# A change to a kernel

A Trainium2 kernel in Tile for eight cores. Each change is traced through the code before it is run; then its result is given, and at the end why.

## The inputs

From the reference program:

~~~python
D_MODEL = 1024
BATCH = 1
SEQ = 2048
DEPTH = 1
N_ATTN_HEADS = 4
ATTN_HEAD_DIM = 64
ATTN_V_DIM = 2 * ATTN_HEAD_DIM
ATTN_WIDTH = N_ATTN_HEADS * ATTN_V_DIM
LRU_WIDTH = D_MODEL - ATTN_WIDTH
LRU_BLOCKS = 8
LRU_BLOCK_DIM = LRU_WIDTH // LRU_BLOCKS
LRU_CONV_WIDTH = 4
LRU_CONV_LEFT = 2
LRU_C = 8.0
N_DIRECTIONS = 2
IN_WIDTH = 3 * ATTN_WIDTH + 2 * LRU_WIDTH
D_FF = 2816
FFN_CONV_WIDTH = 3
FFN_CONV_LEFT = (FFN_CONV_WIDTH - 1) // 2
Q_BLOCK = 128
NORM_EPS = 1e-6
kernel_name = "hymba_diffattn_rglru_convglu_encoder"
_drawn_inputs = setup_float32
def setup_float32(seed: int = 0) -> dict:
    key = jax.random.key(0)
    ks = jax.random.split(key, 24)
    f32 = jnp.float32
    def nrm(k, shape, scale):
        return jax.random.normal(k, shape, f32) * scale
    a0 = jax.random.uniform(ks[12], (DEPTH, N_DIRECTIONS, LRU_WIDTH), f32, 0.9, 0.999)
    s0 = a0 ** (1.0 / LRU_C)
    lru_lambda = jnp.log(s0) - jnp.log1p(-s0)
    return {
        "x": jax.random.normal(ks[0], (BATCH, SEQ, D_MODEL), f32),
        "attn_norm_g": 1.0 + nrm(ks[1], (DEPTH, D_MODEL), 0.02),
        "w_in": nrm(ks[2], (DEPTH, D_MODEL, IN_WIDTH), D_MODEL ** -0.5),
        "lambda_q1": nrm(ks[3], (DEPTH, ATTN_HEAD_DIM), 0.1),
        "lambda_k1": nrm(ks[4], (DEPTH, ATTN_HEAD_DIM), 0.1),
        "lambda_q2": nrm(ks[5], (DEPTH, ATTN_HEAD_DIM), 0.1),
        "lambda_k2": nrm(ks[6], (DEPTH, ATTN_HEAD_DIM), 0.1),
        "subln_g": 1.0 + nrm(ks[7], (DEPTH, ATTN_V_DIM), 0.02),
        "lru_conv_w": nrm(ks[8], (DEPTH, LRU_CONV_WIDTH, LRU_WIDTH), LRU_CONV_WIDTH ** -0.5),
        "lru_conv_b": nrm(ks[9], (DEPTH, LRU_WIDTH), 0.02),
        "lru_w_a": nrm(ks[10], (DEPTH, N_DIRECTIONS, LRU_BLOCKS, LRU_BLOCK_DIM, LRU_BLOCK_DIM), LRU_BLOCK_DIM ** -0.5),
        "lru_b_a": nrm(ks[11], (DEPTH, N_DIRECTIONS, LRU_WIDTH), 0.1),
        "lru_w_x": nrm(ks[13], (DEPTH, N_DIRECTIONS, LRU_BLOCKS, LRU_BLOCK_DIM, LRU_BLOCK_DIM), LRU_BLOCK_DIM ** -0.5),
        "lru_b_x": nrm(ks[14], (DEPTH, N_DIRECTIONS, LRU_WIDTH), 0.1),
        "lru_lambda": lru_lambda,
        "w_out": nrm(ks[15], (DEPTH, D_MODEL, D_MODEL), D_MODEL ** -0.5),
        "ffn_norm_g": 1.0 + nrm(ks[16], (DEPTH, D_MODEL), 0.02),
        "w_up": nrm(ks[17], (DEPTH, D_MODEL, 2 * D_FF), D_MODEL ** -0.5),
        "ffn_conv_w": nrm(ks[18], (DEPTH, FFN_CONV_WIDTH, 2 * D_FF), FFN_CONV_WIDTH ** -0.5),
        "ffn_conv_b": nrm(ks[19], (DEPTH, 2 * D_FF), 0.02),
        "w_down": nrm(ks[20], (DEPTH, D_FF, D_MODEL), D_FF ** -0.5),
        "final_norm_g": 1.0 + nrm(ks[21], (D_MODEL,), 0.02),
    }
def setup_float32(seed=0):
    import zlib
    import numpy as np
    out = dict(_drawn_inputs(seed))
    spreads = {}
    factors = {'lambda_q1': 3.932,
     'lambda_k1': 2.854,
     'lambda_q2': 8.0,
     'subln_g': 5.196,
     'lru_b_a': 5.804,
     'lru_b_x': 4.545,
     'ffn_norm_g': 4.282,
     'ffn_conv_b': 4.373,
     'final_norm_g': 2.746}
    for name, (base, spread) in spreads.items():
        noise = np.random.default_rng([zlib.crc32(name.encode()), seed]).standard_normal(out[name].shape)
        drawn = base * np.exp(spread * noise) if base else spread * noise
        out[name] = __import__('jax').numpy.asarray(drawn.astype(out[name].dtype))
    for name, factor in factors.items():
        out[name] = (out[name] * factor).astype(out[name].dtype)
    return out
def setup_inputs():
    return {k: jnp.asarray(v).astype(jnp.bfloat16) for k, v in setup_float32(0).items()}
~~~

## The kernel

This version passes the check below. Parts that the changes do not touch are left out, as marked.

~~~python
import numpy as np
import ml_dtypes
import concourse.bass as bass
import concourse.tile as tile
from concourse.kernels.custom_comms.operand import get_peer_info
from concourse.libnrt import ArmIdentity
from concourse import mybir
BF = mybir.dt.bfloat16
F32 = mybir.dt.float32
AF = mybir.ActivationFunctionType
ALU = mybir.AluOpType
AX = mybir.AxisListType
GROUPS = [list(range(8))]
EPS = 1e-6
D = 1024
S = 2048
DFF = 2816
KB = 1024
def input_shard_spec():
    ch = ("core_a", "core_b", "hbm")
    return {
        "x": (None, ch, None),
        "lru_conv_w": (None, None, ch),
        "lru_conv_b": (None, ch),
        "lru_w_a": (None, None, ch, None, None),
        "lru_b_a": (None, None, ch),
        "lru_w_x": (None, None, ch, None, None),
        "lru_b_x": (None, None, ch),
        "lru_lambda": (None, None, ch),
    }
# ... lines 31 to 34 left out
    one, zero = np.ones(S), np.zeros(S)
    aug = np.zeros((8, 3, 5, S), np.float32)
    corr = np.zeros((8, 128, 128), np.float32)
# ... lines 38 to 46 left out
        corr[r] = -2.0 * c * np.maximum(j - i, 0)
        sc[r] = [1.0 - r % 2, -(r % 2), 0.0 if r == 0 else 1.0, 0.0 if r == 7 else 1.0]
    return aug.astype(bf), corr.astype(bf), sc
def kernel(tc, ins, outs):
    nc = tc.nc
    with tc.tile_pool(name="sb", bufs=1) as sb, tc.tile_pool(
        name="ps", bufs=1, space=bass.MemoryType.PSUM
    ) as ps:
        ET = mybir.EngineType
        with tc.manual_schedule(engines={ET.PE, ET.Activation, ET.DVE, ET.Pool, ET.SP}):
            _body(tc, nc, ins, outs, sb, ps)
def _body(tc, nc, ins, outs, sb, ps):
    pe, act, dve, pool, sp = nc.tensor, nc.scalar, nc.vector, nc.gpsimd, nc.sync
    cnt = [0]
    def T(shape, dt, off, name):
        cnt[0] += 1
        n = f"{name}_{cnt[0]}"
        return sb.tile(shape, dt, offset=off, name=n, tag=n)
    def P(shape, bank, name, dt=F32):
        cnt[0] += 1
        n = f"{name}_{cnt[0]}"
        return ps.tile(shape, dt, offset=bank * 2048, name=n, tag=n)
    cur = [0]
    def C(shape, dt, name):
        size = int(np.prod(shape[1:])) * (2 if dt == BF else 4)
        size = (size + 31) // 32 * 32
        t = T(shape, dt, cur[0], name)
        cur[0] += size
        return t
# ... lines 76 to 81 left out
    rowmax_d = nc.dram_tensor("rowmax", [16, 128], BF)
    halo_d = nc.dram_tensor("halo_rows", [8, 2, D], BF)
    ident_t = C([128, 128], BF, "ident")
    corr_t = C([128, 128], BF, "corr")
    ident, corr = ident_t[:], corr_t[:]
    ident2t = C([128, 64], BF, "ident2t")
    eps = C([128, 2], F32, "eps")
# ... lines 89 to 93 left out
    gsub = C([128, 1], BF, "gsub")
    gsub32 = C([128, 1], F32, "gsub32")
    gfin = C([128, 512], BF, "gfin")
    cwr = C([44, 4, 128], BF, "cwr")
# ... lines 98 to 100 left out
    kk = C([128, 6], F32, "kk")
    wga = C([128, 2, 64], BF, "wga")
    wgx = C([128, 2, 64], BF, "wgx")
    dg = C([128, 2, 128], BF, "dg")
    lq = C([128, 4, 64], BF, "lq")
    lp = C([128, 2, 64], F32, "lp")
    ls = C([128, 4], F32, "ls")
    fac = C([128, 1], F32, "fac")
    ssq = C([128, 4], F32, "ssq")
    mhalf = C([128, 4], F32, "mhalf")
    half = C([128, 1], F32, "half")
    rs = C([128, 16], F32, "rs")
    rso = C([128, 8], F32, "rso")
    fss = C([128, 8], F32, "fss")
    ones2 = C([128, 2], BF, "ones2")
    nmx = C([128, 2], BF, "nmx")
    gd = C([1, 4], F32, "gd")
    flag = C([1, 1], mybir.dt.int32, "flag")
    mxb = C([128, 16], F32, "mxb")
    nmax = C([128, 16], BF, "nmax")
    nmaxT = C([16, 128], BF, "nmaxT")
    fin_ss = C([128, 8], F32, "fin_ss")
    hcol = C([128, 8, 2], BF, "hcol")
    O_WOUT = 9 * KB
    assert cur[0] <= O_WOUT, cur[0]
    O_WUP = O_WOUT + 16 * KB
    O_WDN = O_WUP + 88 * KB
    O_R = O_WDN + 44 * KB
    cur[0] = O_R
    rQ = C([128, 8, 512], BF, "rQ")
    QR = C([128, 8, 256], BF, "QR")
    V = C([128, 16, 129], BF, "V")
    O_PT = cur[0]
    cur[0] += 6 * KB
    oS = [C([128, 8, 128], BF, "oS") for _ in range(2)]
    O_CS = cur[0]
    cS = [C([128, 8, 128], BF, "cS") for _ in range(2)]
    yr = C([128, 4, 256], BF, "yr")
    O_YSD = cur[0]
# ... lines 140 to 144 left out
    O_TMP = cur[0]
# ... lines 146 to 158 left out
    act.dma_start(out=lpar[:, 7:8], in_=ins["lru_lambda"].rearrange("o d c -> (d c) o"))
    act.dma_start(out=ident, in_=id_d[:, :])
    for t in range(2):
        sp.dma_start(out=xm[:, t, :], in_=x[0, t * 128 : (t + 1) * 128, :])
    sp.dma_start(out=gatt[:], in_=ins["attn_norm_g"][0, :].rearrange("(k p) -> p k", p=128))
    def load_win(c0, n):
        sp.dma_start(
            out=win[:, :, c0 : c0 + n], in_=w_in[0, :, c0 : c0 + n].rearrange("(k p) c -> p k c", p=128)
        )
    for c0 in (1536, 1792, 2048, 2304):
        load_win(c0, 256)
    sp.dma_start(out=wga[0:64], in_=ins["lru_w_a"][0, :, 0].rearrange("d i j -> i d j"))
    sp.dma_start(out=wgx[64:128], in_=ins["lru_w_x"][0, :, 0].rearrange("d i j -> i d j"))
    for c0 in (0, 512):
        load_win(c0, 256)
    for i, nm in enumerate(("lambda_q1", "lambda_k1", "lambda_q2", "lambda_k2")):
        sp.dma_start(out=lq[:, i, :], in_=ins[nm][:, :].to_broadcast([128, 64]))
    for d in range(2):
        pool.dma_start(out=lpar[64 * d : 64 * d + 64, 0:4], in_=ins["lru_conv_w"][0].rearrange("t c -> c t"))
        pool.dma_start(out=lpar[64 * d : 64 * d + 64, 4:5], in_=ins["lru_conv_b"].rearrange("o c -> c o"))
    pool.dma_start(out=lpar[:, 5:6], in_=ins["lru_b_a"].rearrange("o d c -> (d c) o"))
    pool.dma_start(out=lpar[:, 6:7], in_=ins["lru_b_x"].rearrange("o d c -> (d c) o"))
    warm = T([128, 512], BF, O_TMP, "warm")
    dve.memset(warm[:], 0.0)
    dve.memset(eps[:, 0:1], EPS)
    dve.memset(mhalf[:], -0.5)
    dve.memset(half[:], 0.5)
    xr = T([128, S + 4], BF, O_WDN, "xr")
    dve.memset(xr[64:128, 0:1], 0.0)
    dve.memset(xr[64:128, S + 1 : S + 4], 0.0)
    dve.memset(rQ[64:128].bitcast(mybir.dt.uint32), 0)
    dve.memset(QR[64:128].bitcast(mybir.dt.uint32), 0)
    dve.memset(ones2[:], 0.0)
    dve.memset(ones2[0:64, 0:1], 1.0)
    dve.memset(ones2[64:128, 1:2], 1.0)
    def warmup(n, bank=7):
        pw = P([128, 512], bank, "pwarm")
        for _ in range(n):
            pe.matmul(pw[:], warm[:, 0:128], warm[:], start=True, stop=True)
    warmup(16)
    def rstd(ap, eps=EPS):
        if eps:
            pool.tensor_scalar(ap, ap, eps, None, ALU.add)
        pool.tensor_tensor(ap, ap, mhalf[:, 0 : ap.shape[1]], ALU.pow)
    act.activation(junk[:, 0, :], xm[:, 0, :], AF.Square, scale=D**-0.5, accum_out=ssq[:, 0:1])
    dve.tensor_tensor_reduce(
        junk[:, 1, :], xm[:, 1, :], xm[:, 1, :], 1.0 / D, EPS, ALU.mult, ALU.add, ssq[:, 1:2]
    )
    dve.tensor_copy(gatt32[:], gatt[:])
    rstd(ssq[:, 0:1])
    rstd(ssq[:, 1:2], 0.0)
    for t in range(2):
        dve.tensor_scalar(xs[:, t, :], xm[:, t, :], ssq[:, t : t + 1], None, ALU.mult)
    for t in range(2):
        tp = [P([128, 4, 128], 2 * t + e, "tp", BF) for e in range(2)]
        for e in range(2):
            for k in range(4):
                pe.transpose(tp[e][:, k, :], xs[:, t, (4 * e + k) * 128 : (4 * e + k + 1) * 128], ident)
        for k in range(4):
            for e in range(2):
                dst, g = hT[:, 4 * e + k, t * 128 : (t + 1) * 128], gatt32[:, 4 * e + k : 4 * e + k + 1]
                if e:
                    act.activation(dst, tp[e][:, k, :], AF.Copy, scale=g)
                else:
                    dve.tensor_scalar(dst, tp[e][:, k, :], g, None, ALU.mult)
    dve.tensor_copy(kk[:, 0:1], lpar[:, 7:8])
    act.activation(kk[:, 1:2], kk[:, 0:1], AF.Abs)
    act.activation(kk[:, 1:2], kk[:, 1:2], AF.Exp, scale=-1.0)
    act.activation(kk[:, 1:2], kk[:, 1:2], AF.Ln, bias=1.0)
    warmup(4)
    dve.memset(xr[0:64, 0:2], 0.0)
    dve.memset(xr[0:64, S + 2 : S + 4], 0.0)
    dve.memset(sV[:, :, :, 128:129], 1.0)
    dve.tensor_scalar(kk[:, 2:3], kk[:, 0:1], -1.0, 0.0, ALU.mult, ALU.max)
    dve.tensor_tensor(kk[:, 3:4], kk[:, 1:2], kk[:, 2:3], ALU.add)
    dve.tensor_scalar(kk[:, 4:5], kk[:, 3:4], -4.0, None, ALU.mult)
    dve.tensor_scalar(kk[:, 5:6], kk[:, 3:4], 4.0, None, ALU.mult)
    kneg, kpos = kk[:, 4:5], kk[:, 5:6]
    nbk = [0]
    def proj(c0, name):
        nbk[0] += 1
        pg = P([128, 256], 4 + nbk[0] % 4, name)
        for k in range(8):
            pe.matmul(pg[:], win[:, k, c0 : c0 + 128], hT[:, k, :], start=k == 0, stop=k == 7)
        return pg
    def proj_q(m):
        pg = proj(128 * m, "pq")
        for e in range(2):
            dve.tensor_copy(sQ[:, 2 * m + e, 0:256], pg[64 * e : 64 * e + 64, :])
    def proj_k(m):
        pg = proj(512 + 128 * m, "pk")
        for e in range(2):
            dst, src = sQ[:, 2 * m + e, 256:512], pg[64 * e : 64 * e + 64, :]
            if m == 3:
                dve.tensor_copy(dst, src)
            else:
                act.copy(dst, src)
    def proj_v(t, e, eng):
        pv = P([128, 2, 128], (0, 1, 6, 7)[2 * t + e], "pv")
        for k in range(8):
# ... lines 259 to 262 left out
        dst = sV[:, 4 * e : 4 * e + 4, t, 0:128].rearrange("p (i c) n -> p i c n", c=2)
        src = pv[:].rearrange("p i (o n) -> p i o n", o=1).to_broadcast([128, 2, 2, 128])
        if eng is act:
            act.copy(dst, src)
        else:
            dve.tensor_copy(dst, src)
    def alltoall(dst, src, pattern="R p S c -> S p R c", **kw):
        with tc.collective(replica_groups=GROUPS, shared_outs=[dst], sems=1) as cc:
            (recv,) = cc.sems
            cc.remote_dma_broadcast_einops(dst, src, remote_sem=recv, rearrange=pattern, **kw)
            cc.wait_inc(recv, 16, acquire=[dst])
    xcb = T([128, S], BF, O_WDN + 5 * KB, "xcb")
    th_i = T([128, S], BF, O_WDN + 17 * KB, "th_i")
# ... lines 276 to 279 left out
    def conv(c):
        px = P([128, 512], (0, 1, 7, 4)[c], "px")
        for t in range(2):
            o = c * 512 + 2 * t
            pe.matmul(px[:], dg[:, t, :], xr[:, o : o + 512], start=t == 0, stop=t == 1)
        dve.tensor_scalar(xcb[:, c * 512 : c * 512 + 512], px[:], lpar32[:, 4:5], None, ALU.add)
    def half(t, p):
        return t[:, p * 1024 : (p + 1) * 1024]
# ... lines 288 to 303 left out
    def gates_exp(p):
        act.activation(half(aa, p), prs[p], AF.Exp, bias=kneg, scale=kneg)
        act.activation(half(tau, p), prs[p], AF.Tanh, bias=kpos, scale=kpos)
    def gates_sq(p, eng):
        eng.tensor_tensor(half(uu, p), half(aa, p), half(aa, p), ALU.mult)
    def gates_x(p):
        dve.scalar_tensor_tensor(half(th_i, p), half(th_i, p), 1.0, half(xcb, p), ALU.add, ALU.mult)
    def gates_c2(p):
        dve.scalar_tensor_tensor(half(tau, p), half(uu, p), 1.0, half(tau, p), ALU.add, ALU.mult)
    def lru_sqrt():
        act.activation(tau[:], tau[:], AF.Sqrt, scale=0.25)
    def lru_u():
        for p in range(2):
            dve.tensor_tensor(half(uu, p), half(tau, p), half(th_i, p), ALU.mult)
# ... lines 318 to 322 left out
    for c0 in (256, 768):
# ... lines 324 to 346 left out
    for c0 in (1024, 1280):
# ... lines 348 to 387 left out
    dve.tensor_scalar(ls[:, 1:2], ls[:, 0:1], 0.2, None, ALU.add)
    dve.scalar_tensor_tensor(fac[:], ls[:, 1:2], sct[:, 1:2], sct[:, 0:1], ALU.mult, ALU.add)
    sp.dma_start(out=gffn[:], in_=ins["ffn_norm_g"][0, :].rearrange("(k p) -> p k", p=128))
    sp.dma_start(out=gsub[:], in_=ins["subln_g"].rearrange("o p -> p o"))
# ... lines 392 to 400 left out
    w_out = ins["w_out"]
    pool.tensor_copy(wout[0:1, 0, 0:1], V[0:1, 0, 0:1])
    for f in range(4):
        sp.dma_start(out=wout[:, f, :], in_=w_out[0, 128 * f : 128 * f + 128, :])
# ... lines 405 to 409 left out
    wup = [T([128, 2, 2 * DFF], BF, O_WUP + 22 * KB * q, "wup") for q in range(4)]
    wdn = [T([128, D], BF, O_WDN + 2 * KB * f, "wdn") for f in range(22)]
    def load_wup(i, after):
        k, h = i // 2, i % 2
        dst = wup[k // 2][:, k % 2, h * DFF : (h + 1) * DFF]
        pool.tensor_copy(dst[0:1, 0:1], after)
        sp.dma_start(out=dst, in_=ins["w_up"][0, k * 128 : k * 128 + 128, h * DFF : (h + 1) * DFF])
    def load_wdn(f, after):
        dst = wdn[f][:]
        pool.tensor_copy(dst[0:1, 0:1], after)
        sp.dma_start(out=dst, in_=ins["w_down"][0, f * 128 : f * 128 + 128, :])
    steps = [(par, hf, jp) for par in range(2) for hf in range(2) for jp in range(8)]
    pts, pos = {}, {}
    def scores(g, again=False, slot=None):
        par, hf, jp = steps[g]
        blocks = [par + 2 * (4 * hf + b) for b in range(4)]
        ts = slice(par * 128, par * 128 + 128)
        qv = [rQ[:, 4 * hf : 4 * hf + 4, ts], QR[:, 4 * hf : 4 * hf + 4, ts]]
        s = P([128, 2, 512], 4 * (1 - g % 2), "s")
        for jj in range(2):
            j = 2 * jp + jj
            kt = rQ[:, jp, 256 + jj * 128 : 384 + jj * 128]
            nr = sum(1 for b in blocks if b < j)
            dia = j in blocks
            if nr:
                pe.matmul(
                    s[:, jj, 0 : nr * 128], kt, qv[1][:, 0:nr, :], start=True, stop=True, skip_group_check=True
                )
            if nr < 4:
                pe.matmul(
                    s[:, jj, nr * 128 : 512], kt, qv[0][:, nr:4, :], start=True, stop=not dia,
                    skip_group_check=True,
                )
            if dia:
                pe.matmul(
                    s[:, jj, nr * 128 : nr * 128 + 128], ident, corr, start=False, stop=True,
                    skip_group_check=True,
                )
        pt = pts[g] if again else T([128, 2, 512], BF, O_PT + 2 * KB * (g % 3 if slot is None else slot), "pt")
        act.activation(pt[:], s[:], AF.Exp, scale=0.125)
        pts[g] = pt
    def pv(g):
        par, hf, jp = steps[g]
        if jp == 0 and g // 8 not in pos:
            pos[g // 8] = [P([128, 2, 129], 6 + b, "po") for b in range(2)]
        po = pos[g // 8]
        for b2 in range(2):
            for jj in range(2):
                j = 2 * jp + jj
                for e in range(2):
                    b = 2 * b2 + e
                    pe.matmul(
                        po[b2][:, e, :], pts[g][:, jj, b * 128 : (b + 1) * 128], V[:, j, :],
                        start=j == 0 and e == 0, stop=j == 15, skip_group_check=True,
                    )
        if jp == 7:
            g0 = (g // 8) * 4
            last = g == 31
            pc = T([128, 4, 129], F32, O_TMP, "pc")
            if not last:
                dve.tensor_copy(pc[:, 0:2, :], po[0][:])
                act.copy(pc[:, 2:4, :], po[1][:])
            for b in range(2):
                src = po[b] if last else pc[:, 2 * b : 2 * b + 2, :]
                r2 = rs[:, g0 + 2 * b : g0 + 2 * b + 2]
                dve.reciprocal(r2, src[:, :, 128:129])
                dve.tensor_scalar(r2, r2, fac[:, 0:1], None, ALU.mult)
                for e in range(2):
                    c = 2 * b + e
                    dve.tensor_scalar(
                        oS[par][:, 4 * hf + c, :], src[:, e, 0:128], rs[:, g0 + c : g0 + c + 1], None, ALU.mult
                    )
    WUP_STEPS = (0, 2, 3, 5, 6, 8, 9, 11, 17, 18, 20, 21, 23, 24, 26, 27)
    def attn(g0, g1, fill):
        for g in range(g0, g1):
            if g + 1 < 32:
                scores(g + 1)
            if g in WUP_STEPS:
                load_wup(WUP_STEPS.index(g), pts[g][0:1, 0, 0:1])
            pv(g)
            for fn in fill.get(g, ()):
                fn()
    def lru_scan(h):
        hs, order = slice(64 * h, 64 * h + 64), slice(None, None, -1 if h else 1)
        dve.tensor_tensor_scan(hh[hs, order], aa[hs, order], uu[hs, order], 0.0, ALU.mult, ALU.add)
    def lru_out(c):
        py = P([64, 2, 256], 2 + c % 2, "py")
        pe.matmul(py[:], ident2t[:], hh[:, c * 512 : (c + 1) * 512], start=True, stop=True)
        dve.tensor_tensor(
            ysd[:, 2 * c : 2 * c + 2, :], py[:], rG[:, 2 * c : 2 * c + 2, :], ALU.mult
        )
    def lru_send():
        alltoall(yr[:], ysd[:], "R (f p) S c -> S (R p) f c", sizes=dict(f=4))
    hfm = T([128, 8, 258], BF, O_YSD, "hfm")
    class Mix:
        def __init__(self, t):
            ob = O_WDN + 22 * KB + 7 * KB * t
            self.t = t
            self.od = T([128, 4, 128], BF, ob, "od")
            self.osq = T([128, 4, 128], BF, ob + KB, "osq")
            self.onT = T([128, 4, 128], BF, ob + 2 * KB, "onT")
            self.hs = T([128, D], BF, ob + 3 * KB, "hs")
            self.xq = T([128, D], BF, ob + 5 * KB, "xq")
        def a(self):
            t, od = self.t, self.od
            dve.tensor_tensor(od[:], cS[t][:, 0:8:2, :], cS[t][:, 1:8:2, :], ALU.add)
            self.ro = rso[:, 4 * t : 4 * t + 4]
            for h in range(4):
                if t == 0:
                    dve.tensor_tensor_reduce(
                        self.osq[:, h, :], od[:, h, :], od[:, h, :], 1.0 / 128, EPS, ALU.mult, ALU.add,
                        self.ro[:, h : h + 1],
                    )
                else:
                    act.activation(
                        self.osq[:, h, :], od[:, h, :], AF.Square, scale=128**-0.5, accum_out=self.ro[:, h : h + 1]
                    )
            rstd(self.ro, EPS * t)
        def b(self):
            od = self.od
            for h in range(4):
                dve.tensor_scalar(od[:, h, :], od[:, h, :], self.ro[:, h : h + 1], None, ALU.mult)
        def b2(self):
            od = self.od
            tq = P([128, 4, 128], 2, "tq", BF)
            for h in range(4):
                pe.transpose(tq[:, h, :], od[:, h, :], ident)
            if self.t == 0:
                dve.tensor_scalar(self.onT[:], tq[:], gsub32[:, 0:1], None, ALU.mult)
            else:
                act.activation(self.onT[:], tq[:], AF.Copy, scale=gsub32[:, 0:1])
        def c(self, i):
            t = self.t
            if i == 0:
                self.px2 = [P([128, 512], 2 + 4 * t + h, "px2") for h in range(2)]
            ts = slice(t * 128, (t + 1) * 128)
            h = i // 2
            for f in range(4 * (i % 2), 4 * (i % 2) + 4):
                lhs = yr[:, f, ts] if f < 4 else self.onT[:, f - 4, :]
                pe.matmul(
                    self.px2[h][:], lhs, wout[:, (f + 4) % 8, h * 512 : (h + 1) * 512], start=f == 0, stop=f == 7
                )
            if i % 2:
                hsl = slice(h * 512, (h + 1) * 512)
                dve.tensor_tensor(x2[:, t, hsl], self.px2[h][:], xm[:, t, hsl], ALU.add)
        def d(self):
            t = self.t
            self.ss = fss[:, t : t + 1]
            if t == 0:
                dve.tensor_tensor_reduce(
                    self.xq[:], x2[:, t, :], x2[:, t, :], 1.0 / D, EPS, ALU.mult, ALU.add, self.ss
                )
            else:
                act.activation(self.xq[:], x2[:, t, :], AF.Square, scale=D**-0.5, accum_out=self.ss)
            rstd(self.ss, EPS * t)
        def e(self):
            t, hs = self.t, self.hs
            if t == 0:
                dve.tensor_scalar(hs[:], x2[:, t, :], self.ss, None, ALU.mult)
            else:
                act.activation(hs[:], x2[:, t, :], AF.Copy, scale=self.ss)
        def f(self):
            tp = [P([128, 4, 128], 2 + e, "tpn", BF) for e in range(2)]
            for e in range(2):
                for k in range(4):
                    c = (4 * e + k) * 128
                    pe.transpose(tp[e][:, k, :], self.hs[:, c : c + 128], ident)
            for k in range(4):
                for e in range(2):
                    g, dst = gffn32[:, 4 * e + k : 4 * e + k + 1], hfm[:, 4 * e + k, 128 * self.t + 1 : 128 * self.t + 129]
                    if self.t and e:
                        act.activation(dst, tp[e][:, k, :], AF.Copy, scale=g)
                    else:
                        dve.tensor_scalar(dst, tp[e][:, k, :], g, None, ALU.mult)
    def ffn_params():
        pc = P([128, 4, 44], 3, "pc", BF)
        for i in range(4):
            pe.transpose(pc[:, i, :], cwr[:, i, :], ident[0:44, 0:44])
        dve.tensor_copy(cw32[:], pc[:])
        dve.tensor_copy(gffn32[:], gffn[:])
        dve.tensor_scalar(gsub32[:], gsub[:], 0.8, None, ALU.mult)
    def norms():
        pn = P([128, 16, 2], 2, "pn")
        for i in range(16):
            blk = sq[:, i // 4, (i % 4) * 128 : (i % 4) * 128 + 128]
            pe.matmul(pn[:, i, :], blk, ones2[:], start=True, stop=True, skip_group_check=True)
        pv4 = pn[:].rearrange("p (R s t) h -> p s R t h", s=2, t=2)
        for i in range(2):
            dve.tensor_reduce(nmx[:, i : i + 1], pv4[:, i], AX.XYZ, ALU.max)
    def bound():
        pm = P([1, 2, 128], 3, "pm")
        for i in range(2):
            pe.matmul(pm[:, i, :], nmx[:, i : i + 1], ident, start=True, stop=True, skip_group_check=True)
        dve.tensor_reduce(gd[:, 0:2], pm[:], AX.X, ALU.max)
        dve.tensor_tensor(gd[:, 2:3], gd[:, 0:1], gd[:, 1:2], ALU.mult)
        dve.tensor_scalar(flag[:], gd[:, 2:3], (60.0 * 8.0) ** 2, None, ALU.is_gt)
    def guard(g1):
        unsafe = nc.values_load(flag[:], min_val=0, max_val=1)
        with tc.If(unsafe > 0):
            for B in range(16):
                R, ts = B // 2, slice((B % 2) * 128, (B % 2) * 128 + 128)
                pr = P([128, 4, 512], 0, "prow")
                for b in range(4):
                    n = min(max(B + 1 - 4 * b, 0), 4)
                    for q, j0, j1 in ((rQ, 4 * b, 4 * b + n), (QR, 4 * b + n, 4 * b + 4)):
                        if j1 > j0:
                            spans = []
                            while j0 < j1:
                                e = j0 + 1 if j0 % 2 or j1 - j0 == 1 else j1 - (j1 - j0) % 2
                                spans.append((j0, e))
                                j0 = e
                            for k0, k1 in spans:
                                kt = (
                                    rQ[:, k0 // 2 : k1 // 2, 256:512]
                                    if k1 - k0 > 1
                                    else rQ[:, k0 // 2, 256 + (k0 % 2) * 128 : 384 + (k0 % 2) * 128]
                                )
                                dia = k0 <= B < k1
                                pe.matmul(
                                    pr[:, b, (k0 - 4 * b) * 128 : (k1 - 4 * b) * 128], q[:, R, ts], kt,
                                    start=True, stop=not dia, skip_group_check=True,
                                )
                                if dia:
                                    o = (B - 4 * b) * 128
                                    pe.matmul(
                                        pr[:, b, o : o + 128], corr, ident, start=False, stop=True,
                                        skip_group_check=True,
                                    )
                dve.tensor_reduce(mxb[:, B : B + 1], pr[:], AX.XY, ALU.max)
            dve.tensor_scalar(nmax[:], mxb[:], -1.0, None, ALU.mult)
            pT = P([16, 128], 0, "pT", BF)
            pe.transpose(pT[:], nmax[:], ident)
            dve.tensor_copy(nmaxT[:], pT[:])
            pool.dma_start(out=rowmax_d[:, :], in_=nmaxT[:])
            for row in (rQ[68:69, :, 0:256], QR[68:69, :, :]):
                pool.dma_start(out=row, in_=rowmax_d[:, :].rearrange("(o R a) q -> o R (a q)", o=1, a=2))
            for g in range(g1):
                scores(g, slot=(g1 + 1 + g % 2) % 3)
                pv(g)
            scores(g1, again=True)
    scores(0)
    fill = {0: [norms], 1: [bound], 2: [lambda: guard(3), lambda: gates_x(1), lru_u, lambda: lru_scan(0)], 8: [lambda: lru_scan(1)], 12: [lambda: lru_out(0), lambda: lru_out(1)], 13: [lambda: lru_out(2), lambda: lru_out(3)],
            14: [lru_send], 15: [ffn_params]}
    attn(0, 16, fill)
    alltoall(cS[0][:], oS[0][:])
    m0, m1 = Mix(0), Mix(1)
    attn(16, 32, {18: [m0.a], 19: [m0.b], 20: [m0.b2], 22: [lambda: m0.c(0)], 23: [lambda: m0.c(1)], 24: [lambda: m0.c(2)],
                  25: [lambda: m0.c(3)], 26: [m0.d], 28: [m0.e], 29: [m0.f]})
    alltoall(cS[1][:], oS[1][:])
    act.activation(fss[:, 6:7], eps[:, 0:1], AF.Gelu_apprx_tanh)
    NE = 18
    gt = T([128, 22, 256], BF, O_R, "gt")
    hf2 = T([128, 8, 134], BF, O_R + 43 * KB // 2, "hf2")
    nfb = [0]
    def up(f0, f1, src, dsts, fill):
        n = src.shape[2]
        m = n - 2
        wide = n > 256
        prev = None
        def finish(f, ac, gl):
            act.activation(gl[:, 0:m], ac[:, 0, 0:m], AF.Gelu_apprx_tanh)
            for (a, b), o in dsts:
                pool.tensor_tensor(gt[:, f, o : o + b - a], gl[:, a:b], ac[:, 1, a:b], ALU.mult)
        for f in range(f0, f1):
            nfb[0] += 1
            i = nfb[0] % 4
            if wide:
                pu = [P([128, n], (0, 4, 6, 2)[i] + h, "pu") for h in range(2)]
            else:
                pb = P([128, 2, n], (0, 1, 4, 5)[i], "pu")
                pu = [pb[:, h, :] for h in range(2)]
            ac = T([128, 2, 256], F32, O_R + 11 * KB + 2560 * i, "ac")
            gl = T([128, 256], BF, O_R + 13 * KB + 2560 * i, "gl")
            fis = (f, f + 22)
            for half, fi in enumerate(fis):
                for k in range(8):
                    pe.matmul(
                        pu[half][:, 0:n], wup[k // 2][:, k % 2, fi * 128 : (fi + 1) * 128], src[:, k, :],
                        start=k == 0, stop=k == 7,
                    )
            for half, fi in enumerate(fis):
                act.activation(
                    ac[:, half, 0:m], pu[half][:, 1 : m + 1], AF.Identity,
                    bias=cw32[:, 3, fi : fi + 1], scale=cw32[:, 1, fi : fi + 1],
                )
            for tap in (0, 2):
                for half, fi in enumerate(fis):
                    dve.scalar_tensor_tensor(
                        ac[:, half, 0:m], pu[half][:, tap : tap + m], cw32[:, tap, fi : fi + 1], ac[:, half, 0:m],
                        ALU.mult, ALU.add,
                    )
            if prev:
                finish(*prev)
            prev = (f, ac, gl)
            for fn in fill.get(f, ()):
                fn()
        finish(*prev)
    def halo():
        with tc.collective(replica_groups=GROUPS, shared_outs=[halo_d[:, :, :]], sems=2) as cc:
            for i, src in enumerate((m0.hs[0:1, :], m1.hs[127:128, :])):
                cc.remote_dma_broadcast_einops(
                    halo_d[:, i, :], src, remote_sem=cc.sems[i], repeat="R p c -> S (R p) c"
                )
                cc.wait_inc(cc.sems[i], 16, acquire=[halo_d[:, i, :]])
        with nc.allow_non_contiguous_dma(reason="halo"):
            for i, off in ((0, 7), (1, 1)):
                sp.dma_start(
                    out=hcol[:, :, i],
                    in_=halo_d[bass.ds((pid + off) % 8, 1), 1 - i, :].rearrange("o (k p) -> p (o k)", p=128),
                )
    def halo_in():
        for i, col in ((0, 0), (1, 257)):
            dve.scalar_tensor_tensor(
                hfm[:, :, col], hcol[:, :, i], sct[:, 2 + i : 3 + i], gffn32[:], ALU.mult, ALU.mult
            )
    def wd(f0, f1):
        def run():
            for f in range(f0, f1):
                load_wdn(f, hfm[0:1, 0, 257:258] if f >= 11 else cS[1][0:1, 0, 0:1])
        return run
    up(0, NE, hfm[:, :, 1:129], [((0, 126), 1)],
       {1: [m1.a, lambda: m1.c(0)], 2: [lambda: m1.c(2)], 3: [m1.b], 5: [wd(0, 3)], 6: [m1.b2, wd(3, 6)],
        8: [lambda: m1.c(1), lambda: m1.c(3)], 9: [m1.d, wd(6, 11)], 10: [m1.e, halo], 12: [m1.f], 14: [halo_in]})
    pool.tensor_copy(hf2[:, :, 0:3], hfm[:, :, 0:3])
    pool.tensor_copy(hf2[:, :, 3:134], hfm[:, :, 127:258])
    up(NE, 22, hfm, [((0, 256), 0)], {NE: [wd(11, 22)]})
    up(0, NE, hf2, [((3, 132), 127), ((0, 1), 0)], {})
    by_logical = {}
    for k in range(128):
        a = ArmIdentity(k, n=128)
        by_logical[a.logical] = a.pa
    def route(logical):
        info = get_peer_info(by_logical[logical], by_logical[logical - logical % 8])
        return info.peer_pid, info.peer_routing_id, info.peer_dma_mask
    TILES = ((1, 0), (1, 1), (0, 0), (0, 1))
    ev = [T([128, 8, 512], BF, O_WUP + (24 + 8 * i) * KB, "ev") for i in range(4)]
    x2s = [T([128, 512], F32, O_R + (24 + 2 * i) * KB, "x2s") for i in range(4)]
    for i, (t, q) in enumerate(TILES):
        for h in range(2):
            sp.dma_start(
                out=x2s[i][64 * h : 64 * h + 64, :], in_=x2[64 * q : 64 * q + 64, t, 512 * h : 512 * h + 512]
            )
    pair = T([128, 2, 64], F32, O_TMP, "pair")
    for h in range(2):
        dve.tensor_copy(pair[:, h, :], ident2t[:])
    with tc.collective(replica_groups=GROUPS, shared_outs=[e[:] for e in ev], sems=8) as cc:
        cc.wait_entry_barrier(synchronizes=[])
        def finish(i):
            t, q = TILES[i]
            last = i == 3
            xg, fin, fs = parts[i]
            pss = P([128, 1], (0, 4, 1, 5)[i], "pss")
            pe.matmul(pss[:], pair[:].rearrange("p h m -> p (h m)"), fs[:, 0:1], start=True, stop=True)
            dve.tensor_scalar(fs[:, 1:2], pss[:], EPS, None, ALU.add)
            rstd(fs[:, 1:2], 0.0)
            dve.tensor_scalar(fin[:], xg[:], fs[:, 1:2], None, ALU.mult)
            rows = outs[0][0].rearrange("(r t q p) (h n) -> t q h p r n", r=8, t=2, q=2, h=2)[t][q]
            queues = (sp, act) if last else (sp, sp)
            engines = [mybir.EngineType.Pool, mybir.EngineType.SP] + [mybir.EngineType.Activation] * last
            for arm in tc.SwitchCoreId(engines, n=128):
                r = arm.logical % 8
# ... lines 771 to 808 left out
~~~

## The check

Each version is built for the chip and then run in the instruction-level simulator with its race detector on. The run must end, and the outputs must be finite and agree with the reference within bounds. A version can fail by a data race, a semaphore race, a deadlock, NaN or inf, wrong values, a read of memory that it has not written, or a refusal by the build. The simulator fills memory that was never written with NaN and refuses most reads of bytes that still belong to an earlier tile. Tile gives a tile its slot at its first write; tiles of one tag take their slots in the order in which the code first writes them, while other ready work may be reordered; a deadlock over slots is found when the kernel is built.

## Change 1, to the kernel above

~~~diff
--- before.py
+++ after.py
@@ -113,6 +113,7 @@
     rso = C([128, 8], F32, "rso")
     fss = C([128, 8], F32, "fss")
     ones2 = C([128, 2], BF, "ones2")
+    ones = C([128, 128], BF, "ones")
     nmx = C([128, 2], BF, "nmx")
     gd = C([1, 4], F32, "gd")
     flag = C([1, 1], mybir.dt.int32, "flag")
@@ -188,6 +189,7 @@
     dve.memset(xr[64:128, S + 1 : S + 4], 0.0)
     dve.memset(rQ[64:128].bitcast(mybir.dt.uint32), 0)
     dve.memset(QR[64:128].bitcast(mybir.dt.uint32), 0)
+    dve.memset(ones[:], 1.0)
     dve.memset(ones2[:], 0.0)
     dve.memset(ones2[0:64, 0:1], 1.0)
     dve.memset(ones2[64:128, 1:2], 1.0)
@@ -445,47 +447,61 @@
                     s[:, jj, nr * 128 : nr * 128 + 128], ident, corr, start=False, stop=True,
                     skip_group_check=True,
                 )
-        pt = pts[g] if again else T([128, 2, 512], BF, O_PT + 2 * KB * (g % 3 if slot is None else slot), "pt")
+        if not again:
+            i = g % 4 if slot is None else slot
+            pts[g] = T([128, 2, 512], BF, O_PT + 2 * KB * i if i < 3 else O_WDN + 38 * KB, "pt")
+        pt = pts[g]
         act.activation(pt[:], s[:], AF.Exp, scale=0.125)
-        pts[g] = pt
+    acc = T([128, 1024], F32, O_WDN + 40 * KB, "acc")
+    accb = T([128, 1024], BF, O_CS + 2 * KB, "accb")
+    sums = {}
     def pv(g):
         par, hf, jp = steps[g]
-        if jp == 0 and g // 8 not in pos:
-            pos[g // 8] = [P([128, 2, 129], 6 + b, "po") for b in range(2)]
-        po = pos[g // 8]
-        for b2 in range(2):
+        q = g // 8
+        if q not in pos:
+            pos[q] = P([128, 512], 6 + q % 2, "po")
+            if q == 0:
+                sums[q] = P([128, 512], 3, "psum")
+        for jj in range(2):
+            pe.matmul(
+                pos[q][:], V[:, 2 * jp + jj, 0:128], pts[g][:, jj, :], start=jp == 0 and jj == 0,
+                stop=jp == 7 and jj == 1, skip_group_check=True,
+            )
+        if q == 0:
             for jj in range(2):
-                j = 2 * jp + jj
-                for e in range(2):
-                    b = 2 * b2 + e
-                    pe.matmul(
-                        po[b2][:, e, :], pts[g][:, jj, b * 128 : (b + 1) * 128], V[:, j, :],
-                        start=j == 0 and e == 0, stop=j == 15, skip_group_check=True,
-                    )
-        if jp == 7:
-            g0 = (g // 8) * 4
-            last = g == 31
-            pc = T([128, 4, 129], F32, O_TMP, "pc")
-            if not last:
-                dve.tensor_copy(pc[:, 0:2, :], po[0][:])
-                act.copy(pc[:, 2:4, :], po[1][:])
-            for b in range(2):
-                src = po[b] if last else pc[:, 2 * b : 2 * b + 2, :]
-                r2 = rs[:, g0 + 2 * b : g0 + 2 * b + 2]
-                dve.reciprocal(r2, src[:, :, 128:129])
-                dve.tensor_scalar(r2, r2, fac[:, 0:1], None, ALU.mult)
-                for e in range(2):
-                    c = 2 * b + e
-                    dve.tensor_scalar(
-                        oS[par][:, 4 * hf + c, :], src[:, e, 0:128], rs[:, g0 + c : g0 + c + 1], None, ALU.mult
-                    )
+                pe.matmul(
+                    sums[q][:], ones[:], pts[g][:, jj, :], start=jp == 0 and jj == 0, stop=jp == 7 and jj == 1,
+                    skip_group_check=True,
+                )
+        elif jp:
+            a = pts[g - 1][:].rearrange("p j n -> p (j n)") if jp == 1 else acc[:]
+            b = pts[g][:].rearrange("p j n -> p (j n)")
+            o = accb[:] if jp == 7 else acc[:]
+            for eng, c0, c1 in ((dve, 0, SPLIT), (pool, SPLIT, 1024)):
+                eng.tensor_tensor(o[:, c0:c1], a[:, c0:c1], b[:, c0:c1], ALU.add)
+    SPLIT = 640
+    def norm(q):
+        par, hf = q // 2, q % 2
+        if q:
+            sums[q] = P([128, 512], 6 if q == 3 else 3, "psum")
+            for jj in range(2):
+                pe.matmul(
+                    sums[q][:], ones[:], accb[:, jj * 512 : jj * 512 + 512], start=jj == 0, stop=jj == 1,
+                    skip_group_check=True,
+                )
+        rc = T([128, 512], F32, O_TMP, "rc")
+        dve.reciprocal(rc[:], sums[q][:])
+        dst = oS[par][:, 4 * hf : 4 * hf + 4, :].rearrange("p c n -> p (c n)")
+        dve.scalar_tensor_tensor(dst, rc[:], fac[:, 0:1], pos[q][:], ALU.mult, ALU.mult)
     WUP_STEPS = (0, 2, 3, 5, 6, 8, 9, 11, 17, 18, 20, 21, 23, 24, 26, 27)
-    def attn(g0, g1, fill):
+    def attn(g0, g1, pre, fill):
         for g in range(g0, g1):
             if g + 1 < 32:
                 scores(g + 1)
             if g in WUP_STEPS:
                 load_wup(WUP_STEPS.index(g), pts[g][0:1, 0, 0:1])
+            for fn in pre.get(g, ()):
+                fn()
             pv(g)
             for fn in fill.get(g, ()):
                 fn()
@@ -513,31 +529,27 @@
         def a(self):
             t, od = self.t, self.od
             dve.tensor_tensor(od[:], cS[t][:, 0:8:2, :], cS[t][:, 1:8:2, :], ALU.add)
-            self.ro = rso[:, 4 * t : 4 * t + 4]
+            if t == 0:
+                dve.tensor_tensor(self.osq[:], od[:], od[:], ALU.mult)
+            else:
+                act.activation(self.osq[:], od[:], AF.Square)
+        def a2(self):
+            self.ro = rso[:, 4 * self.t : 4 * self.t + 4]
+            pq = P([128, 4], 3, "pq4")
             for h in range(4):
-                if t == 0:
-                    dve.tensor_tensor_reduce(
-                        self.osq[:, h, :], od[:, h, :], od[:, h, :], 1.0 / 128, EPS, ALU.mult, ALU.add,
-                        self.ro[:, h : h + 1],
-                    )
-                else:
-                    act.activation(
-                        self.osq[:, h, :], od[:, h, :], AF.Square, scale=128**-0.5, accum_out=self.ro[:, h : h + 1]
-                    )
-            rstd(self.ro, EPS * t)
+                pe.matmul(
+                    pq[:, h : h + 1], self.osq[:, h, :], ones[:, 0:1], start=True, stop=True, skip_group_check=True
+                )
+            dve.tensor_scalar(self.ro, pq[:], 1.0 / 128, EPS, ALU.mult, ALU.add)
+            rstd(self.ro, 0.0)
         def b(self):
-            od = self.od
             for h in range(4):
-                dve.tensor_scalar(od[:, h, :], od[:, h, :], self.ro[:, h : h + 1], None, ALU.mult)
+                dve.tensor_scalar(self.osq[:, h, :], ident, self.ro[:, h : h + 1], None, ALU.mult)
         def b2(self):
-            od = self.od
-            tq = P([128, 4, 128], 2, "tq", BF)
+            tq = P([128, 4, 128], 3, "tq")
             for h in range(4):
-                pe.transpose(tq[:, h, :], od[:, h, :], ident)
-            if self.t == 0:
-                dve.tensor_scalar(self.onT[:], tq[:], gsub32[:, 0:1], None, ALU.mult)
-            else:
-                act.activation(self.onT[:], tq[:], AF.Copy, scale=gsub32[:, 0:1])
+                pe.matmul(tq[:, h, :], ones[:], self.osq[:, h, :], start=True, stop=True, skip_group_check=True)
+            dve.scalar_tensor_tensor(self.onT[:], self.od[:], gsub32[:, 0:1], tq[:], ALU.mult, ALU.mult)
         def c(self, i):
             t = self.t
             if i == 0:
@@ -597,7 +609,7 @@
         for i in range(2):
             dve.tensor_reduce(nmx[:, i : i + 1], pv4[:, i], AX.XYZ, ALU.max)
     def bound():
-        pm = P([1, 2, 128], 3, "pm")
+        pm = P([1, 2, 128], 2, "pm")
         for i in range(2):
             pe.matmul(pm[:, i, :], nmx[:, i : i + 1], ident, start=True, stop=True, skip_group_check=True)
         dve.tensor_reduce(gd[:, 0:2], pm[:], AX.X, ALU.max)
@@ -644,17 +656,19 @@
             for row in (rQ[68:69, :, 0:256], QR[68:69, :, :]):
                 pool.dma_start(out=row, in_=rowmax_d[:, :].rearrange("(o R a) q -> o R (a q)", o=1, a=2))
             for g in range(g1):
-                scores(g, slot=(g1 + 1 + g % 2) % 3)
+                scores(g, slot=(g1 + 1 + g % 2) % 4)
                 pv(g)
             scores(g1, again=True)
     scores(0)
-    fill = {0: [norms], 1: [bound], 2: [lambda: guard(3), lambda: gates_x(1), lru_u, lambda: lru_scan(0)], 8: [lambda: lru_scan(1)], 12: [lambda: lru_out(0), lambda: lru_out(1)], 13: [lambda: lru_out(2), lambda: lru_out(3)],
-            14: [lru_send], 15: [ffn_params]}
-    attn(0, 16, fill)
-    alltoall(cS[0][:], oS[0][:])
     m0, m1 = Mix(0), Mix(1)
-    attn(16, 32, {18: [m0.a], 19: [m0.b], 20: [m0.b2], 22: [lambda: m0.c(0)], 23: [lambda: m0.c(1)], 24: [lambda: m0.c(2)],
-                  25: [lambda: m0.c(3)], 26: [m0.d], 28: [m0.e], 29: [m0.f]})
+    pre = {8: [lambda: norm(0)], 16: [lambda: norm(1), lambda: alltoall(cS[0][:], oS[0][:])], 24: [lambda: norm(2)],
+           30: [m0.f]}
+    fill = {0: [norms, lambda: gates_x(1)], 1: [bound], 2: [lambda: guard(3), lru_u, lambda: lru_scan(0), lambda: lru_scan(1)],
+            10: [lambda: lru_out(0), lambda: lru_out(1)], 11: [lambda: lru_out(2), lambda: lru_out(3)], 12: [lru_send],
+            13: [ffn_params], 20: [m0.a], 21: [m0.a2], 22: [m0.b, lambda: m0.c(0)], 23: [m0.b2],
+            24: [lambda: m0.c(1)], 25: [lambda: m0.c(2)], 26: [lambda: m0.c(3)], 27: [m0.d], 28: [m0.e]}
+    attn(0, 32, pre, fill)
+    norm(3)
     alltoall(cS[1][:], oS[1][:])
     act.activation(fss[:, 6:7], eps[:, 0:1], AF.Gelu_apprx_tanh)
     NE = 18
@@ -728,7 +742,7 @@
                 load_wdn(f, hfm[0:1, 0, 257:258] if f >= 11 else cS[1][0:1, 0, 0:1])
         return run
     up(0, NE, hfm[:, :, 1:129], [((0, 126), 1)],
-       {1: [m1.a, lambda: m1.c(0)], 2: [lambda: m1.c(2)], 3: [m1.b], 5: [wd(0, 3)], 6: [m1.b2, wd(3, 6)],
+       {1: [lambda: m1.c(0)], 2: [lambda: m1.c(2)], 3: [m1.a], 4: [m1.a2], 5: [m1.b, wd(0, 3)], 6: [m1.b2, wd(3, 6)],
         8: [lambda: m1.c(1), lambda: m1.c(3)], 9: [m1.d, wd(6, 11)], 10: [m1.e, halo], 12: [m1.f], 14: [halo_in]})
     pool.tensor_copy(hf2[:, :, 0:3], hfm[:, :, 0:3])
     pool.tensor_copy(hf2[:, :, 3:134], hfm[:, :, 127:258])
~~~

### Trace

1. The hunks, in order.
 - Constants: adds `ones` [128,128] BF, 256 B, with `dve.memset(ones[:], 1.0)`.
 - `scores`: pt slots become `g % 4`; slot 3 is at `O_WDN + 38 * KB`. Adds `acc` (O_WDN+40 KiB, 4 KiB) and `accb` (O_CS+2 KiB, 2 KiB).
 - `pv`: transposed output `pos[q]`, one bank (6 + q%2). Row sums go through PE into `sums[0]` (bank 3) when q is 0, and through DVE/Pool into `acc`/`accb` otherwise.
 - `norm(q)`: sums in bank 3, or bank 6 for q = 3; `rc` at O_TMP; writes `oS`.
 - `attn`: a `pre` table that runs before `pv`.
 - `Mix.a/a2/b/b2`: work on transposed data, with PSUM tiles in bank 3.
 - `bound`: `pm` moves from bank 3 to bank 2.
 - `guard`: slot modulus 3 becomes 4.
 - Driver: new fill positions, one `attn(0, 32)`, then `norm(3)`. `up`'s fill list is shifted for m1.

2. Constants. The constant area is bounded by `assert cur[0] <= O_WOUT`, 9216 B. The printed tiles come to 5696 B before the change and 5952 B after. Some allocations are left out, so the total cannot be formed; growth is 256 B. `ones` is written once, by the memset before `warmup(16)`, and its first reader is `pv(0)`. That order closes it.

3. Orientation of `pv`. `pe.matmul(pos[q][:], V[:, 2 * jp + jj, 0:128], pts[g][:, jj, :], ...)` has stationary [keys, 128 values] and moving [keys, 512 queries], so the result is [values, queries], 512 fp32, exactly one bank. The sums matmul, with `ones` stationary, puts each query's sum on all 128 partitions. Shapes agree. Each group alone in its bank starts at jp=0, jj=0 and stops at jp=7, jj=1.

4. Is `norm`'s arithmetic legal and complete? `dve.reciprocal(rc[:], sums[q][:])` has one PSUM input. The final `scalar_tensor_tensor` reads `rc` (SBUF), `fac` (a [128,1] scalar) and `pos[q]` (PSUM). The Trainium skill's PSUM page allows a VectorE instruction at most one tensor input from PSUM, and there is one. `oS` blocks 4*hf to 4*hf+3 receive 512 columns, matching the four query blocks.

5. The `acc` chain for q = 1.
 - g=8: jp=0, nothing is added.
 - g=9: jp=1, a = pts[8], b = pts[9], o = acc.
 - g=12: acc += pts[12].
 - g=15: jp=7, o = accb.
 pts[8] is in slot 0 and its next writer is scores(12), issued in iteration 11, after pv(9) read it. DVE takes columns 0..639 and Pool 640..1023; all operands are SBUF and the columns are disjoint. All eight tiles are added once.

6. Can a peer write `cS[1]` while `accb`, at the same bytes, is in use? `norm(3)` reads accb before `alltoall(cS[1][:], oS[1][:])`, and cS[1] is declared in `shared_outs=[dst]`. cS[1]'s first write comes after accb's last read in the program. Peers send under that declaration, and the passing exchange has the same form. No printed line shows an unordered write.

7. Slot 3 of pt and `acc` lie at O_WDN+38..44 KiB. Printed users there are xr (0 to about 4 KiB), xcb (5..9), th_i (17..21) and Mix (22..36). wdn[19..21] are loaded only by `wd(11, 22)`, after attention. The T calls in the four lines after th_i are left out, so whether one covers 38..40 KiB is not visible and no verdict rests on it.

8. Transposed Mix. With `"R p S c -> S p R c"`, cS now carries p = value, c = query. `pq[:, h:h+1]` = osq.T @ ones gives per-query sums. `b` builds diagonal matrices in osq after a2 has read osq. `b2`'s ones.T @ diag gives ro[query] on every partition, and onT = od * gsub32 * tq is [value, query], as `c` needs for `lhs`. The scalar is per value partition, so this closes.

9. Later bank 3 users in program order:
 - `lru_out(1)` and `lru_out(3)` at 10 and 11, after norm(0) at pre[8];
 - `ffn_params` at 13;
 - norm(1) at pre[16];
 - m0.a2 at 21 and m0.b2 at 23;
 - norm(2) at pre[24];
 - px2[1], first written by c(2) at 25, then m0.f at pre[30].
 Each tile's last access precedes the next tile's first write. px2[1] is made at 22 but gets its slot at 25, so it holds nothing earlier. Bank 6 for sums[3] follows pos[2], read at norm(2). These close.

10. The first eight steps, bank 3. `if q == 0: sums[q] = P([128, 512], 3, "psum")` is written by pv(0) at g=0, and added to by pv(1) to pv(7). It is read last by `norm(0)`, which is `pre = {8: ...}`. So sums[0] owns bank 3 from g=0 until iteration 8. `bound` at fill[1] moved to bank 2 accordingly. `norms` at fill[0] is in bank 2.

11. What else touches banks 0..3 in that span? fill[2] runs `guard(3)`. It makes `pr = P([128, 4, 512], 0, "prow")`: 4*512*4 = 8192 B from bank 0, that is banks 0, 1, 2 and 3. At trip B=0, b=3 it writes `pr[:, 3, ...]`, all of bank 3, and `dve.tensor_reduce(mxb..., pr[:], ...)` reads all four banks.

12. Is sums[0] finished by then? No. After fill[2] come pv(3) to pv(7) with `start=False`, then norm(0). Inside the guard itself, `pv(g)` for g = 0, 1, 2 writes the same `sums[0]` again: `if q not in pos` is false, so no new tile is made. The same sums[0] is accessed before, inside and after a block whose prow needs its bank.

13. Does the recomputation make this safe? Arithmetically, pv(0)'s `start=True` would begin the group afresh, so the numbers could be repaired if bytes could simply be overwritten. Slots do not work that way: prow takes its slot at its first write, and that needs sums[0] released. The release depends on all of sums[0]'s accessors, norm(0) included. Those are later in the manual order of PE and DVE than prow's matmuls and reduce. prow waits for norm(0), and norm(0) stands behind prow.

14. Before the change, was bank 3 free there? The old `po` tiles were in banks 6 and 7 and were the only live accumulators. pn in bank 2 and pm in bank 3 had been read by DVE before guard. s for scores(3), in banks 0 and 1, is read by its exp before guard, and `scores(g1, again=True)` makes a new s. So prow formerly overlapped only finished tiles; the overlap is new. Whether the If is taken at run time does not matter, since its instructions are built either way.

15. Guard slots: (4 + g%2) % 4 gives 0, 1, 0. pts[3] sits in slot 3, untouched, and is rewritten by again=True; old pts[0..2] have been used. No fault there.

16. Ranking. The certain fault is prow over live sums[0], a cycle over PSUM bank 3 met at build time on every schedule. The unseen O_WDN tiles are only a possibility. A builder that let prow take the bank early would leave sums[0] to be used over another tile's bytes, the less likely form. The forecast is a deadlock found when the kernel is built.

Verdict before the run: it deadlocks (chance of passing: 10 in 100).

### Result

The version deadlocked.

~~~text
concourse.bass_interp.DeadlockException: Deadlock detected!
Tile prow_156_750 (needed by I-751, InstMatmult from kernel.py::640) is waiting for a slot of tag 'prow_156' (without tag= or offset=, a tile's tag is its name) of pool 'ps' (bufs=1); live tiles on the bytes of that tag's free slots: psum_149_679.
If tiles on the same bytes must be live at the same time, give one of them other bytes, for example with offset= or a larger ring window.
Core 0, ins I-752, InstMatmult from kernel.py::646 deadlocked waiting for instruction I-751, InstMatmult from kernel.py::640 to start in instruction I-752
Core 0, ins I-753, InstMatmult from kernel.py::640 deadlocked waiting for instruction I-752, InstMatmult from kernel.py::646 to start in instruction I-753
Core 0, ins I-754, InstMatmult from kernel.py::640 deadlocked waiting for instruction I-753, InstMatmult from kernel.py::640 to start in instruction I-754
Core 0, ins I-754, InstMatmult from kernel.py::640 deadlocked waiting for instruction I-752, InstMatmult from kernel.py::646 to start in instruction I-754
Core 0, ins I-755, InstMatmult from kernel.py::640 deadlocked waiting for instruction I-754, InstMatmult from kernel.py::640 to start in instruction I-755
Core 0, ins I-756, InstMatmult from kernel.py::640 deadlocked waiting for instruction I-752, InstMatmult from kernels/tile_own_e
~~~

## Why change 1 failed

Another version passed the same check. Against the failing version:

~~~diff
--- before.py
+++ after.py
@@ -117,7 +117,8 @@
     nmx = C([128, 2], BF, "nmx")
     gd = C([1, 4], F32, "gd")
     flag = C([1, 1], mybir.dt.int32, "flag")
-    mxb = C([128, 16], F32, "mxb")
+    mxb = C([128, 16, 2], F32, "mxb")
+    mxr = C([128, 16], F32, "mxr")
     nmax = C([128, 16], BF, "nmax")
     nmaxT = C([16, 128], BF, "nmaxT")
     fin_ss = C([128, 8], F32, "fin_ss")
@@ -620,7 +621,8 @@
         with tc.If(unsafe > 0):
             for B in range(16):
                 R, ts = B // 2, slice((B % 2) * 128, (B % 2) * 128 + 128)
-                pr = P([128, 4, 512], 0, "prow")
+                prs2 = [P([128, 2, 512], 4 * h, "prow") for h in range(2)]
+                pr = [prs2[b // 2][:, b % 2, :] for b in range(4)]
                 for b in range(4):
                     n = min(max(B + 1 - 4 * b, 0), 4)
                     for q, j0, j1 in ((rQ, 4 * b, 4 * b + n), (QR, 4 * b + n, 4 * b + 4)):
@@ -638,17 +640,19 @@
                                 )
                                 dia = k0 <= B < k1
                                 pe.matmul(
-                                    pr[:, b, (k0 - 4 * b) * 128 : (k1 - 4 * b) * 128], q[:, R, ts], kt,
+                                    pr[b][:, (k0 - 4 * b) * 128 : (k1 - 4 * b) * 128], q[:, R, ts], kt,
                                     start=True, stop=not dia, skip_group_check=True,
                                 )
                                 if dia:
                                     o = (B - 4 * b) * 128
                                     pe.matmul(
-                                        pr[:, b, o : o + 128], corr, ident, start=False, stop=True,
+                                        pr[b][:, o : o + 128], corr, ident, start=False, stop=True,
                                         skip_group_check=True,
                                     )
-                dve.tensor_reduce(mxb[:, B : B + 1], pr[:], AX.XY, ALU.max)
-            dve.tensor_scalar(nmax[:], mxb[:], -1.0, None, ALU.mult)
+                for h in range(2):
+                    dve.tensor_reduce(mxb[:, B, h : h + 1], prs2[h][:], AX.XY, ALU.max)
+            dve.tensor_reduce(mxr[:], mxb[:], AX.X, ALU.max)
+            dve.tensor_scalar(nmax[:], mxr[:], -1.0, None, ALU.mult)
             pT = P([16, 128], 0, "pT", BF)
             pe.transpose(pT[:], nmax[:], ident)
             dve.tensor_copy(nmaxT[:], pT[:])
~~~

The change makes `sums[q] = P([128, 512], 3, "psum")` a live accumulator in bank 3. `pv(0)` first writes it, `pv` keeps adding to it until g=7, and `norm(0)` in `pre[8]` reads it last. In between, `fill[2]` runs `guard(3)`, whose `pr = P([128, 4, 512], 0, "prow")` covers 4*512*4 = 8192 B from bank 0, that is banks 0 to 3. prow can take its bytes only when psum is released. That release needs the later `pv` matmuls and `norm(0)`, which stand behind prow's matmuls in the manual order. The message names the pair: prow_156_750 waits for a slot, and psum_149_679 is the live tile.

The rule comes from the message and the stated slot rule: a tile's first write waits while another live tile holds its bytes.

The repair replaces prow by `prs2 = [P([128, 2, 512], 4 * h, "prow") for h in range(2)]`: banks 0, 1 and 4, 5. Bank 3 stays with psum and bank 6 with `pos[0]`. Two reduces into `mxb[:, B, h : h + 1]`, then one into `mxr`, keep the same row maximum. This cures the overlap; it does not silence the check.

On a chip. The build stops while the instructions are being ordered, so no program exists and nothing reaches a chip.

The trace in hindsight. Steps 10 to 13 decided it, with bank 3 held from g=0 to `norm(0)`. Recounted on the printed lines, step 9's list of later bank 3 users stops at m0.f: it omits m1.a2, m1.b2 and m1.f inside the first `up`, and the wide `up` tiles in banks 2 and 3. Step 7 (tiles at O_WDN+38 KiB) rested on left-out lines, and step 6 on the form of the passing exchange. The later passing version leaves slot 3, `acc` and `accb` unchanged, so the check found no fault in them. Step 16's alternative, a builder that lets prow take the bank early, is settled: the builder made prow wait.

To carry over. When a change keeps a PSUM accumulator open across more steps, list every tile first written in that span, conditional blocks included, and compare the full bank range of each with the accumulator's bank.
